# A change to a kernel

A Trainium2 kernel in raw Bass. Each change is traced through the code before it is run; then its result is given, and at the end why.

## The inputs

From the reference program:

~~~python
D_MODEL = 1024
BATCH = 1
SEQ = 512
DEPTH = 2
GRID_W = 64
CTX_LEN = 256
N_MIXERS = 2
N_CONV_LAYERS = (DEPTH + 1) // 2
N_ATTN_LAYERS = DEPTH // 2
CONV_WIDTH = 31
HEAD_DIM = 64
N_HEADS = D_MODEL // HEAD_DIM
N_KV_HEADS = N_HEADS // 4
GQA_GROUP = N_HEADS // N_KV_HEADS
QKV_DIM = (N_HEADS + 2 * N_KV_HEADS) * HEAD_DIM
WINDOW = 128
BLOCK = 128
ROPE_BASE = 10000.0
D_FF = 2816
FFN_CONV_WIDTH = 3
EPS = 1e-6
NEG = -1e30
DEPTH_2 = 1
MIX_WIDTH = D_MODEL
ATTN_HEADS = 6
ATTN_KV_HEADS = 2
ATTN_GROUP = ATTN_HEADS // ATTN_KV_HEADS
ATTN_WIDTH = ATTN_HEADS * HEAD_DIM
ATTN_KV_WIDTH = ATTN_KV_HEADS * HEAD_DIM
BLOCK_Q = 128
N_BUCKETS = 32
MAX_EXACT = N_BUCKETS // 2
MAX_DISTANCE = WINDOW
RWKV_HEADS = 6
RWKV_HEAD_DIM = 64
RWKV_WIDTH = RWKV_HEADS * RWKV_HEAD_DIM
D_DECAY_LORA = 32
D_AAA_LORA = 32
D_MV_LORA = 16
D_GATE_LORA = 64
RWKV_SHIFT_COLS = 3 * RWKV_WIDTH + D_DECAY_LORA + D_AAA_LORA + D_GATE_LORA
MEM_TOKENS = 256
MEM_HEADS = 4
CONV_WIDTH_2 = 3
def setup_inputs(seed=0):
    out = dict(first_inputs(seed))
    for name, value in second_inputs(seed + 1).items():
        if name != "x":
            out[name + "_2"] = value
    return out
def setup_inputs(seed=0):
    import zlib
    import numpy as np
    out = dict(_drawn_inputs(seed))
    spreads = {}
    factors = {'norm1_g': 3.09,
     'conv_b_pw1': 8.0,
     'conv_b_dw': 4.605,
     'conv_ln_g': 2.749,
     'conv_ln_b': 7.936,
     'conv_b_pw2': 4.519,
     'attn_sink': 64.0,
     'ffn_b_dw': 4.151,
     'attn_q_norm_2': 5.678,
     'attn_k_norm_2': 5.225,
     'attn_sinks_2': 41.488,
     'rwkv_w2_2': 8.394,
     'rwkv_k_k_2': 26.946,
     'rwkv_ln_b_2': 33.91,
     'mem_norm_g_2': 6.989,
     'mem_q_norm_2': 8.0,
     'mem_k_norm_2': 8.0,
     'conv_b_2': 11.91,
     'rel_bias_2': 4.381,
     'rwkv_a2_2': 3.026,
     'rwkv_k_a_2': 4.545,
     'rwkv_ln_w_2': 6.387,
     'ffn_norm_g_2': 2.743}
    for name, (base, spread) in spreads.items():
        noise = np.random.default_rng([zlib.crc32(name.encode()), seed]).standard_normal(out[name].shape)
        drawn = base * np.exp(spread * noise) if base else spread * noise
        out[name] = jnp.asarray(drawn.astype(out[name].dtype))
    for name, factor in factors.items():
        out[name] = (out[name] * factor).astype(out[name].dtype)
    return out
~~~

## The kernel

This version passes the check below. Parts that the changes do not touch are left out, as marked.

~~~python
from contextlib import ExitStack
import concourse.bass as bass
from concourse import mybir
import numpy as np
P = 128
D = 1024
KD = D // P
SEQ = 512
CTX = 256
TOK = SEQ + CTX
DFF = 2816
FT = DFF // P
HALF = FT // 2
HD = 64
# ... lines 15 to 31 left out
LEVELS = 6
def done(n):
    return n + LEAD
# ... lines 35 to 52 left out
STREAMS += [("qkv", 12, 8), ("wo", 8, 8)]
# ... lines 54 to 89 left out
    before = np.where(k >= q, 0.0, NEG).astype(np.float32)
    after = np.where(k <= q, 0.0, NEG).astype(np.float32)
# ... lines 92 to 116 left out
class Program:
    def __init__(self, nc, ctx, A):
# ... lines 119 to 125 left out
        def at(name, offset, shape, dt=F32):
            return nc.alloc_sbuf_tensor_at(name, [P] + shape, dt, offset=offset)
# ... lines 128 to 169 left out
        r_s = region(8 * TOK * 4)
        self.r_s = r_s
        assert self.top <= nc.sbuf_usable_end, (self.top, nc.sbuf_usable_end)
        ln = TOK * 4
        self.n_sq = at("n_sq", r_s, [2, TOK])
        self.n_t = at("n_t", r_s + 2 * ln, [2, TOK])
        self.n_y = at("n_y", r_s + 4 * ln, [2, TOK])
        self.f_a = at("f_a", r_s, [2, TOK])
        self.f_b = at("f_b", r_s + 2 * ln, [2, TOK])
        self.gate = at("gate", r_s + 6 * ln, [2, TOK])
        self.mod_t = at("mod_t", r_s + 6 * ln, [2, P])
        self.x_rows = at("x_rows", r_g, [6, D])
        self.p_rows = at("p_rows", r_g + 6 * D * 4, [PT, P])
        self.m_rows = at("m_rows", r_s + 12288, [2, D])
        self.rt = at("rt", r_s + 20480, [SEQ])
        self.rt0 = at("rt0", r_s + 11264, [SEQ])
# ... lines 186 to 192 left out
        r_tail = r_g + KD * (self.vw + TOK) * 4
        ada_tail = at("ada_tail", r_tail, [2, KD, 256])
        assert r_tail + 2 * KD * 256 * 4 <= r_g + 2 * HALF * TOK * 4
        ada_x = at("ada_x", r_x, [6, KD, 256])
        ada_s = at("ada_s", r_s, [2, KD, 256])
        self.ada_first = [ada_x[:, i, :, :] for i in range(6)] + [ada_tail[:, i, :, :] for i in range(2)]
        self.ada_ring = [ada_tail[:, i, :, :] for i in range(2)] + [ada_s[:, i, :, :] for i in range(2)]
        self.vp = at("vp", r_g, [3, self.vw])
        r_pc = r_g + (3 * self.vw * 4 + 31) // 32 * 32
        self.pc = at("pc", r_pc, [2, TOK])
        self.pt = at("pt", r_pc + 2 * TOK * 4, [PT_RING, TOK])
        assert r_pc + (2 + PT_RING) * TOK * 4 <= r_g + KD * self.vw * 4
        self.cv = at("cv", r_g + KD * self.vw * 4, [KD, TOK])
        o = r_g
        def nxt(name, shape, dt=F32):
            nonlocal o
            t = at(name, o, shape, dt)
            o += int(np.prod(shape)) * 4
            return t
        self.kf = nxt("kf", [2 * SEQ + 2 * P])
        self.q2 = nxt("q2", [8, 2, SEQ], F32R)
        r_k = o
        self.k_hi = nxt("k_hi", [4, TOK], F32R)
        self.k_lo = nxt("k_lo", [4, TOK], F32R)
        self.fr = nxt("fr", [4 * P], F32R)
        self.nsk = nxt("nsk", [16])
        assert o <= r_g + 2 * HALF * TOK * 4, o - r_g
# ... lines 220 to 226 stand in the diff
        assert o <= r_s + 8 * ln
        o = r_s
        self.p2 = nxt("p2", [3, 264])
        self.pt2 = nxt("pt2", [2, 2 * 6 * P])
        assert o <= r_s + 16 * 1024
        o = r_s + 16 * 1024
        self.bias_lo = nxt("bias_lo", [6, 2 * P], F32R)
        k2_lo = [nxt("k2_lo0", [SEQ], F32R), at("k2_lo1", self.mod_rows_at, [SEQ], F32R)]
        self.k2_lo = k2_lo
        assert o <= r_s + 8 * ln
        o = r_g
        self.k2_hi = nxt("k2_hi", [2, SEQ], F32R)
        self.fr2 = nxt("fr2", [2 * P], F32R)
        assert o <= r_g + 2 * 640 * 4
        o = r_g + 2 * 640 * 4
        self.pj_r = at("pj_r", o, [17, SEQ], F32R)
        self.pj = nxt("pj", [17, SEQ])
        r_mkv = o
        self.mkv = nxt("mkv", [4, CTX])
        self.ks = nxt("ks", [3 * P + 2 * P + 4 * P + 7 * P])[:, 0:9 * P + (LEVELS + 1) * HD]
        r_b = o
        self.bias = nxt("bias", [6, 2 * P], F32R)
        self.lw = nxt("lw", [384])
        self.w0b = nxt("w0b", [384])
        r_av = o
        self.av = nxt("av", [3, SEQ])
        assert o <= r_g + 2 * HALF * TOK * 4, o - r_g
# ... lines 254 to 257 left out
        self.tz = at("tz", r_s + 13312, [6, 2 * P])
        o = r_s
# ... lines 260 to 262 left out
        assert o <= r_s + 6 * 512 * 4
        o = r_s + 6 * 512 * 4
        self.ex = nxt("ex", [2, 3, SEQ])
        o = r_s
        self.m4 = nxt("m4", [2, 6, 512])
        assert o <= r_s + 8 * ln
# ... lines 269 to 284 left out
        self.at = at
        self.ps = ctx.enter_context(nc.psum_tensor("ps", [P, 4096], F32))
    def sem(self, name, counting=True):
        return self.ctx.enter_context(self.nc.semaphore(name))
    def pair(self, n, lo=0, hi=TOK):
        return self.ps[:, n * 1024 + lo:n * 1024 + hi]
    def col(self, name, r=0):
        c = COL[name] + r
        return self.prm[:, c:c + 1]
    def col_at(self, name, r):
        return self.prm[:, bass.ds(r + COL[name], 1)]
def chunks(eng, n):
    full = (n - 2) // 4
    if full >= 2:
        with eng.Fori(0, full) as it:
            for u in range(4):
                yield it, u
    else:
        full = 0
    for i in range(4 * full, n):
        yield i // 4, i % 4
def build(nc, A, out, stop=None):
    with ExitStack() as ctx:
        build_in(nc, ctx, A, out, stop)
def build_in(nc, ctx, A, out, stop):
    M = Program(nc, ctx, A)
    sem = M.sem
    ident, ones, head1 = M.kb[:, 0:P], M.kb[:, P:2 * P], M.kb[:, 2 * P:3 * P]
    s_kb = sem("s_kb", False)
    s_cst = sem("s_cst", False)
    s_rows = sem("s_rows", False)
    s_raw = [sem(f"s_raw{i}", False) for i in range(2)]
    s_ada = [sem(f"s_ada{i}", False) for i in range(ADA_FIRST)]
    s_mod = [sem(f"s_mod{i}", False) for i in range(4)]
# ... lines 319 to 324 stand in the diff
    lo_ready = sem("lo_ready")
    tile_done = sem("tile_done")
    evac = sem("evac")
    ada_used = sem("ada_used")
    start_t = sem("start_t")
    start_c = sem("start_c")
    zero_ready = sem("zero_ready")
    sc_ready = sem("sc_ready")
    mod_rows = sem("mod_rows")
    mod_t = sem("mod_t")
    mod_ready = sem("mod_ready")
    sq_ready = sem("sq_ready")
    sq_used = sem("sq_used")
    stat_ready = sem("stat_ready")
    rms_ready = sem("rms_ready")
    rstd_ready = sem("rstd_ready")
    t_ready = sem("t_ready")
    y_ready = sem("y_ready")
    x_ready = sem("x_ready")
    h_ready = sem("h_ready")
    half_tile = sem("half_tile")
    half_h = sem("half_h")
    half_stat = sem("half_stat")
    half_sd = sem("half_sd")
    half_rt = sem("half_rt")
    half_back = sem("half_back")
    half_t = sem("half_t")
    half_y = sem("half_y")
    half_x = sem("half_x")
    rest_r = sem("rest_r")
    rest_t = sem("rest_t")
    rest_y = sem("rest_y")
    gate_ready = sem("gate_ready")
    v_ready = sem("v_ready")
    tap_done = sem("tap_done")
    pool_tap = sem("pool_tap")
    tap_prod = sem("tap_prod")
    cv_ready = sem("cv_ready")
    cv_cent = sem("cv_cent")
    diag_ready = sem("diag_ready")
    pe_taps = sem("pe_taps")
    ln_sd = sem("ln_sd")
    ln_rt = sem("ln_rt")
    ln_back = sem("ln_back")
    mu_ready = sem("mu_ready")
    mid_ready = sem("mid_ready")
    taps_ready = sem("taps_ready")
    silu_ready = sem("silu_ready")
    prod_ready = sem("prod_ready")
    ghi_ready = sem("ghi_ready")
# ... lines 375 to 381 stand in the diff
    att_s = sem("att_s")
    att_m = sem("att_m")
    att_p = sem("att_p")
    att_n = sem("att_n")
    att_t = sem("att_t")
    att_ea = sem("att_ea")
    att_ed = sem("att_ed")
    att_o = sem("att_o")
    att_h = sem("att_h")
    att_x = sem("att_x")
    fr_ready = sem("fr_ready")
    q_sum = sem("q_sum")
    q_hi = sem("q_hi")
    q_lo = sem("q_lo")
    k_lo = sem("k_lo")
    H_STAGE = ["start", "pw2", "down00", "down01", "wo", "down10", "down11", "w_out",
               "down20", "down21"]
    H = {s: 8 * (i + 1) for i, s in enumerate(H_STAGE)}
    order = ["start", "ada", "n10", "pw1", "ln", "pw2", "n20", "ffn0", "n11", "qkv", "attn", "wo",
             "n21", "ffn1", "final", "mix", "w_in", "mixers", "w_out", "ffn2_norm", "ffn2"]
    if stop:
        order = order[:order.index(stop) + 1]
    streams_of = {"pw1": ["pw1"], "pw2": ["pw2"], "qkv": ["qkv"], "wo": ["wo"],
                  "w_in": ["mem_kv", "w_in"], "w_out": ["w_out"]}
    for b in range(3):
        streams_of[f"ffn{b}"] = [f"{d}{b}{hf}" for hf in (0, 1) for d in ("up", "down")]
    used_streams = [s for st in order for s in streams_of.get(st, [])]
    q_end = sum(N_CHUNKS[s] for s in used_streams)
    def rows(ap, kt):
        return ap.rearrange("(kt p) c -> p kt c", p=P)
    w_src = {"pw1": rows(A["conv_w_pw1"][0], 8), "pw2": rows(A["conv_w_pw2"][0], 8),
             "qkv": rows(A["attn_w_qkv"][0], 8), "wo": rows(A["attn_w_o"][0], 8),
# ... lines 414 to 429 left out
    def load_stream(sp, name):
        K, q0 = ROWS_OF[name], Q0[name]
        n, full = N_CHUNKS[name], N_CHUNKS[name] // 4
        def one(it, u):
# ... lines 434 to 437 left out
            sp.wait_ge(lo_ready, done(q0 + 4 * it + u - 1))
            sp.dma_start(M.raw[:, slot, 0:K * P].rearrange("p (k c) -> p k c", c=P),
                         w_src[name][:, :, bass.ds(c, P)]).then_inc(s_raw[slot], 16)
        if full >= 2 and name not in ("qkv", "w_in"):
# ... lines 442 to 446 left out
        for i in range(4 * full, n):
            if name == "qkv" and i == 2:
                sp.wait_ge(tile_done, done(Q0["qkv"]))
# ... lines 450 to 453 left out
    def low_stream(pool, name, first=0, last=None):
        K, q0 = ROWS_OF[name], Q0[name]
        n, full = N_CHUNKS[name], N_CHUNKS[name] // 4
        def one(it, u):
            slot = (q0 + u) % 2
            pool.wait_ge(hi_ready, done(q0 + 4 * it + u + 1))
            pool.tensor_tensor(M.w_lo[:, slot, 0:K * P], M.raw[:, slot, 0:K * P],
                               M.w_hi[:, slot, 0:K * P].bitcast(F32), ALU.subtract).then_inc(lo_ready, 1)
# ... lines 462 to 473 left out
    AFTER = {"up00": "n20", "qkv": "n11", "up10": "n21"}
    def low_rest(pool, name):
        K, q0 = ROWS_OF[name], Q0[name]
        for it, u in peeled_chunks(pool, N_CHUNKS[name]):
# ... lines 478 to 481 left out
            pool.tensor_tensor(M.w_lo[:, slot, 0:K * P], M.raw[:, slot, 0:K * P],
                               M.w_hi[:, slot, 0:K * P].bitcast(F32), ALU.subtract).then_inc(lo_ready, 1)
# ... lines 484 to 507 left out
    def tile_products(pe, name, u, t0, tn, k, at=None, ends=None):
# ... lines 509 to 513 left out
        at = t0 if at is None else at
# ... lines 515 to 519 left out
    def chunk_start(pe, name, it, u):
        q0 = Q0[name]
        pe.wait_ge(lo_ready, done(q0 + 4 * it + u + 1))
# ... lines 523 to 575 left out
        at = {"pw2": (2, 7), "down01": (0, 5), "wo": (0, 5)}[name]
# ... lines 577 to 626 left out
    def start_sp(sp):
        sp.dma_start(M.kb[:, :], A["k_base"]).then_inc(s_kb, 16)
        sp.wait_ge(zero_ready, done(1))
        for name, r in PARAM_ROWS:
            src = A[name]
            if name.endswith("norm_2") and r == 1:
                c = COL[name]
                for half in (0, 1):
                    sp.dma_start(M.p_rows[c % P:c % P + 1, c // P, half * HD:(half + 1) * HD], src)\
# ... lines 636 to 665 left out
    def pw1_sp(sp):
        def w(i):
# ... lines 668 to 670 left out
            if i >= 2:
                sp.wait_ge(lo_ready, done(q0 + i - 1))
# ... lines 673 to 719 left out
    def start_act(act):
# ... lines 721 to 729 left out
        act.wait_ge(zero_ready, done(2))
# ... lines 731 to 741 left out
        at = mods_at(g) + n % 4 // 2 * P
# ... lines 743 to 770 left out
    def group_act(act, g, layer, column):
# ... lines 772 to 774 left out
        rows_ = M.mod_rows[:, g % 4 * 256:(g % 4 + 1) * 256]
        act.activation(rows_, M.ps[:, mods_at(g):mods_at(g) + 256], ACT.Copy).then_inc(mod_rows, 1)
# ... lines 777 to 779 left out
        at = layer * 6 * D + column
        dst = mod_dram[:, at:at + 1024].rearrange("s (j q c) -> s q j c", j=2, q=4)
        for q in range(4):
            act.dma_start(dst[:, q, :, :], rows_[32 * q:32 * q + 2, :].rearrange("s (j c) -> s j c", j=2))\
# ... lines 784 to 791 left out
    def taps_pe(pe, j):
        pe.wait_ge(v_ready, done(j + 1))
        pe.wait_ge(diag_ready, done(j + 1))
# ... lines 795 to 858 left out
    NORM_Q = {"n10": 0, "ln": Q0["pw2"], "n20": Q0["up00"], "n11": Q0["qkv"], "n21": Q0["up10"]}
# ... lines 860 to 903 left out
    def square_act(act, name, n):
        before = sums_before(name)
# ... lines 906 to 912 left out
        if n == 0:
# ... lines 914 to 916 left out
            if name == "n21":
                act.wait_ge(att_x, done(16))
# ... lines 919 to 955 left out
        at = part_cols(norm, part)[0]
# ... lines 957 to 981 left out
    def half_low_dve(dve, norm, k):
# ... lines 983 to 985 left out
        dve.scalar_tensor_tensor(out=M.x_lo[:, k, t0:t1], in0=half_ps(norm, k), scalar=half_scale(norm, 0, k)[1],
                                 in1=M.x_hi[:, k, t0:t1].bitcast(F32), op0=ALU.add, op1=ALU.subtract).then_inc(half_x, 1)
# ... lines 988 to 1002 left out
    def rest_high_act(act, norm, k):
        t0, t1 = PARTS[norm][1]
        act.wait_ge(rest_t, done(8 * SPLIT.index(norm) + k + 1))
# ... lines 1006 to 1011 left out
    def rest_pool(pool, norm):
        t0, t1 = PARTS[norm][1]
        ni = SPLIT.index(norm)
        def low(k):
            pool.wait_ge(rest_y, done(8 * ni + k + 1))
            pool.tensor_tensor(M.x_lo[:, k, t0:t1], M.n_y[:, k % 2, t0:t1], M.x_hi[:, k, t0:t1].bitcast(F32),
                               ALU.subtract).then_inc(x_ready, 1)
        pool.wait_ge(rest_r, done(ni + 1))
        for k in range(KD):
            wait_h(pool, norm, k, 1)
            pool.tensor_tensor(rest_tile(norm, k), M.h[:, k, t0:t1], rest_root(norm), ALU.mult).then_inc(rest_t, 1)
# ... lines 1023 to 1102 left out
    mix_stat, mix_t, mix_sd = sem("mix_stat"), sem("mix_t"), sem("mix_sd")
    ffn2_stat, ffn2_sd = sem("ffn2_stat"), sem("ffn2_sd")
    scaled = sem("scaled")
# ... lines 1106 to 1123 left out
    def parts_dve(dve, X, k):
        t0, t1 = X.cols
        dve.wait_ge(X.high, done(k + 1))
        dve.scalar_tensor_tensor(out=X.lo[:, k, :], in0=M.h[:, k, t0:t1], scalar=X.gain(k),
                                 in1=X.hi[:, k, :].bitcast(F32), op0=ALU.mult, op1=ALU.subtract).then_inc(X.x, 1)
# ... lines 1129 to 1155 left out
    def mix_stats_act(act):
        act.wait_ge(mix_t, done(1))
# ... lines 1158 to 1163 left out
    def mix_stats_dve(dve):
# ... lines 1165 to 1167 left out
        dve.tensor_tensor(M.rt0[:, :], odd(3), M.rt0[:, :], ALU.add).then_inc(mix_t, 1)
# ... lines 1169 to 1212 left out
    def norm_dve(dve, name):
# ... lines 1214 to 1225 left out
        def low(k):
            dve.wait_ge(y_ready, done(8 * i + k + 1))
            dve.tensor_tensor(M.x_lo[:, k, 0:w], M.n_y[:, k % 2, 0:w], M.x_hi[:, k, 0:w].bitcast(F32),
                              ALU.subtract).then_inc(x_ready, 1)
# ... lines 1230 to 1235 left out
    def prime(eng, sems):
        for s_ in sems:
            eng.drain().then_inc(s_, LEAD)
# ... lines 1239 to 1250 left out
    h_count = {"start": "start", "ada": "start", "n10": "start", "pw1": "start", "ln": "start", "pw2": "pw2",
               "n20": "pw2", "ffn0": "down01", "n11": "down01", "qkv": "down01", "attn": "down01", "wo": "wo",
# ... lines 1253 to 1271 left out
    M.rows_out_t = rows_out
# ... lines 1273 to 1279 left out
    def pw1_dve(dve):
# ... lines 1281 to 1290 left out
        dve.wait_ge(zero_ready, done(3))
        gated(0)
        for j in range(8):
# ... lines 1294 to 1309 left out
            dve.wait_ge(pool_tap, done(SUMS * (j + 1)))
            dve.tensor_tensor(M.pair(j % 2), M.pc[:, j % 2, :], M.pair(j % 2), ALU.add).then_inc(tap_done, 1)
    SUMS = POOL_TAPS - 1
    def tap_act(act, j, n):
# ... lines 1314 to 1318 left out
        elif m >= PT_RING:
            act.wait_ge(pool_tap, done(m - PT_RING + 1))
# ... lines 1321 to 1323 left out
        for t0, t1, at in ((0, SEQ, VLAT), (SEQ, TOK, VCTX)):
            ins = act.activation(dst[:, t0:t1], M.vp[:, j % 3, at - PAD + tap:at - PAD + tap + t1 - t0], ACT.Identity,
                                 scale=M.prm[:, c:c + 1], bias=0.0)
        ins.then_inc(tap_prod, 1)
    def sum_pool(pool, j, n):
        m = SUMS * j + n - 1
        acc = M.pc[:, j % 2, :]
        pool.wait_ge(tap_prod, done(POOL_TAPS * j + n + 1))
        if n > 1:
            pool.wait_ge(pool_tap, done(m))
        pool.tensor_tensor(acc, acc, M.pt[:, m % PT_RING, :], ALU.add).then_inc(pool_tap, 1)
# ... lines 1335 to 1421 left out
    def diag_pool(pool, j):
# ... lines 1423 to 1427 left out
        ins.then_inc(diag_ready, 1)
# ... lines 1429 to 1498 left out
    def up_act(act, b, hf, w):
# ... lines 1500 to 1502 left out
        for i in range(2 * HALF):
# ... lines 1504 to 1510 left out
            if b == 2:
                act.wait_ge(scaled, done(g + (1 - 4 * HALF)))
# ... lines 1513 to 1524 left out
    def up_dve(dve, b, hf, w):
# ... lines 1526 to 1529 left out
        for it, u in chunks(dve, 2 * HALF):
            if b == 2:
# ... lines 1532 to 1534 left out
                if u % 2:
                    ins.then_inc(scaled, 1)
# ... lines 1537 to 1558 left out
            dve.tensor_tensor(g_lo[:, bass.ds(j, 1), 0:w], M.pair(pb, 0, w),
                              g_hi[:, bass.ds(j, 1), 0:w].bitcast(F32), ALU.subtract).then_inc(g_ready, 1)
# ... lines 1561 to 1609 left out
        def __init__(self, scores, nk, parts, place, at=0, sink=None):
# ... lines 1611 to 1643 left out
    def att_pe(pe, X, first=None):
# ... lines 1645 to 1652 left out
        def turn(u):
            x = X.units[u]
            pe.wait_ge(att_n, done(X.u0 + u + 1))
            for m, (k0, nk, _) in enumerate(x.parts):
                j = X.piece[u] + m
                if j >= 3:
# ... lines 1659 to 1661 left out
                    else:
                        pe.wait_ge(att_ed, done(X.ed0 + count))
# ... lines 1664 to 1667 left out
        def values(g, quarter):
            grp, e = X.groups[g], X.last[g]
            if quarter == 0:
                pe.wait_ge(att_ea, done(X.ea0 + X.brought_a[e]))
                pe.wait_ge(att_ed, done(X.ed0 + X.brought_d[e]))
                if g:
                    pe.wait_ge(att_x, done(X.g0 + g))
# ... lines 1675 to 1703 left out
    def att_dve(dve, X):
        n_u = len(X.units)
        def negated(u):
# ... lines 1707 to 1710 left out
            if x.sink:
                dve.tensor_scalar(M.sm_neg[:, b:b + 1], M.sm_max[:, b:b + 1], -SCALE, x.sink[1], ALU.mult, ALU.min)\
                    .then_inc(att_m, 1)
            else:
                dve.tensor_scalar(M.sm_neg[:, b:b + 1], M.sm_max[:, b:b + 1], -SCALE, None, ALU.mult).then_inc(att_m, 1)
        def inverse(u):
# ... lines 1717 to 1724 left out
            dve.tensor_scalar(p, p, M.sm_rd[:, b:b + 1], None, ALU.mult).then_inc(att_n, 1)
        def low(g):
            grp = X.groups[g]
            dve.wait_ge(att_h, done(X.g0 + g + 1))
            dve.tensor_tensor(grp.lo, grp.acc, grp.hi.bitcast(F32), ALU.subtract).then_inc(att_x, 1)
        for u in range(n_u + LOW):
# ... lines 1731 to 1734 left out
            if 0 <= u - OUT_D < n_u:
                bring_out(dve, dve.tensor_copy, X, u - OUT_D, "D", att_t, att_ed)
            for g in X.groups_at(u, LOW):
                low(g)
    def att_act(act, X):
        n_u = len(X.units)
        def exps(u):
            x, b = X.units[u], u % 4
            act.wait_ge(att_m, done(X.u0 + u + 1))
            if u >= 3:
                act.wait_ge(att_t, done(X.t0 + X.turned[u - 3]))
            if x.sink:
                act.activation(M.sm_e[:, b:b + 1], M.sm_neg[:, b:b + 1], ACT.Exp, scale=1.0, bias=x.sink[0])
            act.activation(X.p[:, u % 3, 0:x.nk], M.pair(u % 2, x.at, x.at + x.nk), ACT.Exp, scale=SCALE,
                           bias=M.sm_neg[:, b:b + 1], accum_out=M.sm_sum[:, b:b + 1])
            act.drain().then_inc(att_p, 1)
        def copy(dst, src):
            return act.activation(dst, src, ACT.Copy)
        def high_part(g):
            grp = X.groups[g]
            act.wait_ge(att_o, done(X.g0 + g + 1))
            act.activation(grp.hi, grp.acc, ACT.Copy).then_inc(att_h, 1)
        for u in range(n_u + LOW):
            if u < n_u:
                exps(u)
            if 0 <= u - OUT_A < n_u:
                bring_out(act, copy, X, u - OUT_A, "A", att_t, att_ea)
            for g in X.groups_at(u, HIGH):
                high_part(g)
    kf_cos, kf_sin = M.kf[:, 0:SEQ], M.kf[:, SEQ:2 * SEQ]
    kf_mask = 2 * SEQ
    def qkv_segs(it, u):
        return LAT if not isinstance(it, int) or 4 * it + u < 8 else BOTH
    QUARTERS = [slice(32 * i, 32 * i + 32) for i in range(4)]
    def rope_ps(n):
        return M.pair((Q0["qkv"] + n) % 4, SEQ, 2 * SEQ)
    def qkv_ps(n, t0=0, t1=SEQ):
# ... lines 1772 to 1778 stand in the diff
            act.wait_ge(q_sum, done(n + 1))
# ... lines 1780 to 1795 stand in the diff
                keys_high(2)
                keys_high(3)
            act.wait_ge(tile_done, done(q0 + n + 1))
            if 8 <= n < 10:
                act.activation(M.k_[:, n - 8, SEQ:TOK], qkv_ps(n, SEQ, TOK), ACT.Copy)
            if n < 10:
# ... lines 1802 to 1807 stand in the diff
                act.activation(M.fr[:, 2 * P:4 * P], M.kf[:, kf_mask:kf_mask + 2 * P], ACT.Copy).then_inc(fr_ready, 1)
            if 2 <= n < 10:
                split(n - 2)
            if n == 9:
                keys_high(0)
                keys_high(1)
    def qkv_pe(pe):
        first_two_halves(pe, "qkv", "n11", 1)
        for n in range(12):
            if n >= 4:
                if n < 8:
                    pe.wait_ge(q_lo, done(n - 3))
                else:
                    pe.wait_ge(q_lo, done(min(n - 3, 8)))
            if n >= 12 - 2:
                pe.wait_ge(evac, done(Q0["qkv"] + n - 1))
            if n == 8:
                pe.wait_ge(x_ready, done(8 * (NN["n11"] + 1)))
            if n >= 2:
                products(pe, "qkv", n // 4, n % 4, qkv_segs(n // 4, n % 4))
            if n == 2:
                pe.wait_ge(half_sd, done(2 * SPLIT.index("n11") + 2))
            if n == 3:
                pe.wait_ge(rest_r, done(SPLIT.index("n11") + 1))
    def qkv_dve(dve):
        dve.wait_ge(s_kf, 16)
        def low(n):
            dve.wait_ge(q_hi, done(n + 1))
# ... lines 1836 to 1848 stand in the diff
            dve.wait_ge(rope_r, done(n + 1))
# ... lines 1850 to 1856 stand in the diff
            else:
                dve.tensor_tensor(M.k_[:, n - 8, 0:SEQ], rope_ps(n), M.gate[:, n % 2, 0:SEQ], ALU.add).then_inc(rope_c, 1)
            if n == 5:
# ... lines 1860 to 1867 stand in the diff
            for c in range(2):
                at = 2048 + t * 256 + c * P
                mm = pe.transpose(M.ps[:, at:at + P], M.v_[:, c, t * P:(t + 1) * P], ident)
        mm.then_inc(turn_t, 1)
    def values_turned_act(act):
        act.wait_ge(turn_t, done(1))
        act.activation(M.vt, M.ps[:, 2048:2048 + 1536].rearrange("p (t c) -> p t c", c=256), ACT.Copy).then_inc(turn_c, 1)
    def groups1():
        eye_r = M.fr[:, 0:P]
        before, after = M.fr[:, 2 * P:3 * P], M.fr[:, 3 * P:4 * P]
        out_ = []
        for g in range(4):
            for i in range(4):
                lo, hi = max(i - 1, 0), min(i + 1, 3)
                nb = (hi - lo + 1) * P
                nk = CTX + nb
                heads = []
                for r in range(4):
                    q = M.q2[:, 2 * g + r // 2, r % 2, i * P:(i + 1) * P]
                    h = 4 * g + r
                    at = SEQ - nb
                    scores = [(at, nb, q, M.k_hi[:, g, lo * P:(hi + 1) * P], True),
                              (at, nb, q, M.k_lo[:, g, lo * P:(hi + 1) * P], False)]
                    if lo < i:
                        scores.append((at, P, eye_r, before, False))
                    if hi > i:
                        scores.append((SEQ - P, P, eye_r, after, False))
                    scores += [(SEQ, CTX, q, M.k_hi[:, g, SEQ:TOK], True), (SEQ, CTX, q, M.k_lo[:, g, SEQ:TOK], False)]
                    def place(pt, r=r):
                        return pt.rearrange("p (t r k) -> p t r k", r=4, k=P)[:, :, r, :]
                    heads.append(Unit(scores, nk, [(0, nb, "A"), (nb, CTX, "A")], place, at,
                                      (M.sinks[:, h:h + 1], M.nsk[:, h:h + 1])))
                def products(pt, g=g, tiles=list(range(lo, hi + 1)) + [4, 5]):
                    pt4 = pt.rearrange("p (t r k) -> p t r k", r=4, k=P)
                    for n, t in enumerate(tiles):
                        for a in (0, 1):
                            yield (M.ps[a * HD:(a + 1) * HD, OUT_BANK * 512:OUT_BANK * 512 + 2 * P]
                                   .rearrange("p (c k) -> p c k", c=2),
                                   M.vt[:, t, g * HD:(g + 1) * HD], pt4[:, n, a::2, :], n == 0, n == len(tiles) - 1)
                t_ = slice(i * P, (i + 1) * P)
                out_.append(Group(heads, products,
                                  M.ps[:, OUT_BANK * 512:OUT_BANK * 512 + 2 * P].rearrange("p (c k) -> p c k", c=2),
                                  M.x_hi[:, 2 * g:2 * g + 2, t_], M.x_lo[:, 2 * g:2 * g + 2, t_]))
        return out_
    ATT1 = Attention(groups1(), M.p1, M.pt1, (0, 0, 0, 0, 0))
# ... lines 1913 to 1919 stand in the diff
        att_dve(dve, ATT1)
    def wo_dve(dve):
        q0 = Q0["wo"]
        def piece(n):
            m = PIECES[n][0]
            piece_dve(dve, "wo", n, M.mods[:, 48 + 16 + m, 0:1])
        for m in range(6):
            dve.wait_ge(tile_done, done(q0 + m + 1))
            o = M.h[:, m, 0:SEQ]
            dve.scalar_tensor_tensor(out=o, in0=M.pair((q0 + m) % 4, 0, SEQ), scalar=M.mods[:, 48 + 16 + m, 0:1],
                                     in1=o, op0=ALU.mult, op1=ALU.add).then_inc(evac, 1)
            dve.drain().then_inc(h_ready, 1)
            early_dve(dve, "wo", m)
        tail_dve(dve, "wo", piece)
    class Steps:
        def __init__(self, name, names):
            self.sem, self.names, self.next = sem(name), names, 0
        def after(self, eng, name):
            eng.wait_ge(self.sem, done(self.names.index(name) + 1))
        def mark(self, ins, name):
            assert self.names[self.next] == name, (self.names[self.next], name)
            self.next += 1
            ins.then_inc(self.sem, 1)
    N4, C3 = range(4), range(3)
    def tensor_steps(n):
        last = {e: [f"{s}{n - 1}" for s in x] if n else [] for e, x in
                {-1: ["x0a"], 0: ["ua"], 1: ["x0b"], 2: ["ub"], 3: ["s", "y"], 5: ["yt"]}.items()}
        out_ = [f"mat0{n}", f"mat1{n}"] + last[-1] + [f"m00{n}", f"m01{n}"] + last[0]
# ... lines 1948 to 1977 left out
    V_S = Steps("step_v", ["fr", "head6", "head7", "head0", "head1", "qlo0", "head2", "qlo1", "head3", "qlo2", "y7", "head4",
                           "y8", "head5", "qlo4", "y9", "qlo5", "y10", "mklo", "y11", "y12", "y13", "klo", "y14",
                           "y15", "y16", "blo"] + [f"z{n}" for n in N4]
                + ["rk0", "roots", "rk1", "kn0", "bonus0", "abc0", "rk2", "kn1", "bonus1", "abc1", "kn2", "bonus2", "abc2"]
                + ["ezs"]
                + [x for n in N4 for x in vector_steps(n)] + ["lo2", "var3", "yn3", "y33", "lo3"])
    P_S = Steps("step_p", [f"{x}{c}" for c in C3 for x in ("kk", "sq")] + [f"lv{e}{gr}{n}" for n in N4 for e in range(1, LEVELS) for gr in (0, 1)])
# ... lines 1985 to 2056 left out
        V_S.mark(dve.scalar_tensor_tensor(out=x if i in (3, 6, 7) else odd(r, w), in0=x, scalar=M.col(gain),
                                          in1=odd(r, w), op0=ALU.mult, op1=ALU.mult), f"head{i}")
    def q_a(i, rows_):
        return M.pj_r[rows_, i if i < 4 else 11 + i, :].rearrange("p (a b) -> p a b", a=2)
    def q_b(i, rows_):
        if i < 4:
            return M.h_r[rows_, 2 * i:2 * i + 2, SEQ:TOK]
        return M.x_hi[rows_, 2 * i - 4:2 * i - 2, SEQ:TOK]
    UP, LO = slice(0, HD), slice(HD, P)
    def q_ps(i, rows_):
        return odd(head_tile(i)[3])[rows_, :].rearrange("p (a b) -> p a b", a=2)
# ... lines 2068 to 2071 left out
    def q_low(dve, i):
        S_S.after(dve, f"qhi{i}")
        dve.tensor_tensor(q_a(i, LO), q_ps(i, UP), q_a(i, UP).bitcast(F32), ALU.subtract)
        V_S.mark(dve.tensor_tensor(q_b(i, UP), q_ps(i, LO), q_b(i, LO).bitcast(F32), ALU.subtract), f"qlo{i}")
# ... lines 2076 to 2178 left out
    def w_in_dve(dve):
# ... lines 2180 to 2194 left out
        for p in range(17):
# ... lines 2196 to 2203 left out
            if p == 0:
                S_S.after(dve, "fr")
                V_S.mark(dve.scalar_tensor_tensor(out=M.sk2[HD:P, :, :], in0=M.sinks[HD:P, 16:22].unsqueeze(2)
                                                  .to_broadcast([HD, 6, 2]), scalar=1.0 / (HD * SCALE),
                                                  in1=M.sk2[HD:P, :, :].bitcast(F32), op0=ALU.mult, op1=ALU.subtract), "fr")
# ... lines 2209 to 2214 left out
            if p == 10:
                S_S.after(dve, "mkhi")
                for b in (0, 1):
                    ins = dve.tensor_tensor(M.x_lo[:, 2 * b:2 * b + 2, SEQ:TOK], halves(odd(b)),
                                            M.x_hi[:, 2 * b:2 * b + 2, SEQ:TOK].bitcast(F32), ALU.subtract)
# ... lines 2220 to 2223 left out
            if p == 13:
                S_S.after(dve, "khi")
                for g in (0, 1):
                    ins = dve.tensor_tensor(M.k2_lo[g][:, :], odd(g), M.k2_hi[:, g, :].bitcast(F32), ALU.subtract)
                V_S.mark(ins, "klo")
            if p == 16:
                S_S.after(dve, "bhi")
                for n in range(3):
                    ins = dve.scalar_tensor_tensor(out=M.bias_lo[:, 2 * n:2 * n + 2, :], in0=halves(odd(BIAS_BANK[n])),
                                                   scalar=1.0 / SCALE, in1=M.bias[:, 2 * n:2 * n + 2, :].bitcast(F32),
                                                   op0=ALU.mult, op1=ALU.subtract)
                V_S.mark(ins, "blo")
        add_previous(16)
    def groups2():
        out_ = []
        for i in range(4):
# ... lines 2240 to 2242 left out
            for hh in range(6):
# ... lines 2244 to 2246 left out
                q = (q_a, q_b)[hh % 2](c, slice(0, P))[:, i // 2, i % 2 * P:(i % 2 + 1) * P]
# ... lines 2248 to 2264 left out
            t_ = slice(i * P, (i + 1) * P)
# ... lines 2266 to 2268 left out
        for hh in range(4):
            rows_ = slice(HD * (hh % 2), HD * (hh % 2) + HD)
            heads = []
            for i in range(4):
                def place(pt, i=i):
                    return pt[:, 0:8 * P].rearrange("p (t r k) -> p t r k", r=4, k=P)[:, :, i, :]
                q = (q_a, q_b)[hh % 2](4 + hh // 2, slice(0, P))[:, i // 2, i % 2 * P:(i % 2 + 1) * P]
                heads.append(Unit([(0, CTX, q, M.x_hi[:, hh, SEQ:TOK], True), (0, CTX, q, M.x_lo[:, hh, SEQ:TOK], False)],
                                  CTX, [(0, CTX, "AD"[i % 2])], place))
            def products(pt, hh=hh, rows_=rows_):
                for t in range(2):
                    yield (M.ps[rows_, OUT_BANK * 512:OUT_BANK * 512 + SEQ],
                           M.pj[:, 3, t * 256 + hh * HD:t * 256 + (hh + 1) * HD], pt[:, t * SEQ:(t + 1) * SEQ],
                           t == 0, t == 1)
            out_.append(Group(heads, products, M.ps[rows_, OUT_BANK * 512:OUT_BANK * 512 + SEQ],
                              M.x_hi[rows_, 6 + hh // 2, 0:SEQ], M.x_lo[rows_, 6 + hh // 2, 0:SEQ]))
# ... lines 2285 to 2299 left out
    def rw_pre_dve(dve):
# ... lines 2301 to 2303 left out
        P_S.after(dve, "sq2")
        def keys(c):
            S_S.after(dve, f"a{c}")
            dve.tensor_scalar(M.dd[:, :], a_t[c], 1.0, M.col("rwkv_k_a_2", c), ALU.subtract, ALU.mult)
# ... lines 2308 to 2343 left out
    def rw_pre_act(act):
# ... lines 2345 to 2364 left out
        def exps(c):
# ... lines 2366 to 2369 left out
            for n in N4:
                t = slice(n * P, (n + 1) * P)
# ... lines 2372 to 2389 left out
    def rw_pre_pe(pe):
        P_S.after(pe, "sq2")
# ... lines 2392 to 2398 left out
        pe.wait_ge(att_x, done(ATT2.after_all()[1]))
# ... lines 2400 to 2449 left out
    def head_rows(hh):
        return slice(HD * (hh % 2), HD * (hh % 2) + HD)
    def by_parity(hh):
        at = (6 + hh % 2) * 512 + (hh // 2) * HD
# ... lines 2454 to 2462 left out
    def level(eng, n, e, gr):
        hs = slice(3 * gr, 3 * gr + 3)
        return eng.tensor_tensor(M.lv[:, hs, :], M.m4[:, n % 2, hs, 0:HD],
                                 k_level(e).unsqueeze(1).to_broadcast([P, 3, HD]), ALU.mult)
    def rw_pre_pool(pool):
        pool.wait_ge(evac, done(Q0["w_out"]))
        for c in C3:
            P_S.mark(pool.tensor_scalar(M.kk[:, c, :], k_t[c], M.col("rwkv_k_k_2", c), zero_col, ALU.mult, ALU.add), f"kk{c}")
            P_S.after(pool, f"kk{c}")
            P_S.mark(pool.tensor_tensor(M.kk_sq[:, c, :], M.kk[:, c, :], M.kk[:, c, :], ALU.mult), f"sq{c}")
    def rw_pool(pool):
        for n in N4:
            for e in range(1, LEVELS):
                for gr in (0, 1):
# ... lines 2477 to 2480 left out
                    P_S.mark(level(pool, n, e, gr), f"lv{e}{gr}{n}")
    HALVES = (slice(0, HD), slice(HD, P))
    def rw_pe(pe):
        def mats(n):
            t = slice(n * P, (n + 1) * P)
            t0, t1 = slice(n * P, n * P + HD), slice(n * P + HD, (n + 1) * P)
# ... lines 2487 to 2512 left out
        def level_times_inv(n, e, gr, hs):
            P_S.after(pe, f"lv{e}{gr}{n}")
# ... lines 2515 to 2532 left out
        def tokens(n, q_):
            t = slice(n * P, (n + 1) * P)
# ... lines 2535 to 2542 left out
        def x0(n, half):
            b = HALVES[half]
            if half == 0:
# ... lines 2546 to 2550 left out
            t = slice(n * P + half * HD, n * P + half * HD + HD)
            for c in C3:
                pair_ = (2 * c, 2 * c + 1)
                for hh in pair_:
                    mm = pe.matmul(by_parity(hh)[b, :], M.m4[:, n % 2, hh, 2 * P + half * HD:2 * P + half * HD + HD],
                                   M.tok[:, 2, hh * HD:(hh + 1) * HD], start=True, stop=(n == 0 and half == 0))
                for hh in pair_ if n else ():
                    r = head_rows(hh)
                    mm = pe.matmul(by_parity(hh)[b, :], kk_t[c][r, t], M.z[r, c, :], start=False, stop=(half == 0))
                for hh in pair_ if half else ():
                    mm = pe.matmul(by_parity(hh)[b, :], M.m4[:, n % 2, hh, HD:P],
                                   M.u[:, hh * HD:(hh + 1) * HD], start=False, stop=True)
            T_S.mark(mm, f"x0{'ab'[half]}{n}")
        def u(n, half):
            b = HALVES[half]
            S_S.after(pe, f"x0{'ab'[half]}{n}")
# ... lines 2567 to 2569 left out
            T_S.mark(mm, f"u{'ab'[half]}{n}")
# ... lines 2571 to 2583 left out
        def y(n):
            S_S.after(pe, f"ub{n}")
            t = slice(n * P, (n + 1) * P)
# ... lines 2587 to 2629 left out
        for half in (0, 1):
            x0(3, half)
            u(3, half)
# ... lines 2633 to 2650 left out
    def rw_act(act):
        def x0(n, half):
            b = HALVES[half]
            T_S.after(act, f"x0{'ab'[half]}{n}")
            for p in (0, 1):
                ins = act.activation(of_parity(M.x0[b, :], p), heads(bank(6 + p, 192)[b, :]), ACT.Copy)
            S_S.mark(ins, f"x0{'ab'[half]}{n}")
        def u(n, half):
            b = HALVES[half]
            T_S.after(act, f"u{'ab'[half]}{n}")
            S_S.mark(act.activation(M.u[b, :], bank(6)[b, :], ACT.Copy), f"u{'ab'[half]}{n}")
# ... lines 2662 to 2697 left out
        for half in (0, 1):
            x0(3, half)
            u(3, half)
        for step in (deviation, turned, high_part):
            step(3)
    def rw_dve(dve):
        eye3 = k_eye.unsqueeze(1).to_broadcast([P, 3, HD])
        def masked(n, gr):
            hs = slice(3 * gr, 3 * gr + 3)
# ... lines 2707 to 2712 left out
        def inv_start(n, gr):
            hs = slice(3 * gr, 3 * gr + 3)
# ... lines 2715 to 2719 left out
        def inv_sums(n, e, gr):
            hs = slice(3 * gr, 3 * gr + 3)
# ... lines 2722 to 2767 left out
        def low_part(n):
            S_S.after(dve, f"hi{n}")
            V_S.mark(dve.tensor_tensor(M.x_lo[:, 3:6, n * P:(n + 1) * P], M.y1[:, :, :],
                                       M.x_hi[:, 3:6, n * P:(n + 1) * P].bitcast(F32), ALU.subtract), f"lo{n}")
        of_last = {3: (variance,), 4: (normed, state), 5: (gated,)}
        for n in N4:
            if n == 0:
                S_S.after(dve, "zero")
            if n == 1:
                dve.wait_ge(zero_ready, done(4))
# ... lines 2778 to 2791 left out
    def w_out_dve(dve):
        q0 = Q0["w_out"]
        def final(m):
            o = M.h[:, m, 0:SEQ]
            dve.scalar_tensor_tensor(out=o, in0=o, scalar=M.col("final_g", m), in1=M.r1[:, :], op0=ALU.mult, op1=ALU.mult)
        final(0)
        for m in range(8):
            if m < 7:
                final(m + 1)
            dve.drain()
            dve.wait_ge(tile_done, done(q0 + m + 1))
            o = M.h[:, m, 0:SEQ]
            dve.tensor_tensor(o, M.pair((q0 + m) % 4, 0, SEQ), o, ALU.add).then_inc(evac, 1)
            dve.drain().then_inc(h_ready, 1)
            early_dve(dve, "w_out", m)
        early_dve(dve, "w_out", 8)
    M.n_param_dma = count_param_dmas()
    block = ctx.enter_context(nc.Block())
    @block.sync
    def _(sp):
        prime(sp, [])
        start_sp(sp)
        ada_first_load(sp, range(ADA_BY_ACT, ADA_FIRST))
        for name in used_streams:
            if name == "pw1":
                pw1_sp(sp)
            else:
                load_stream(sp, name)
# ... lines 2820 to 2826 stand in the diff
        pool.memset(M.one[:, 2:3], 0.0)
        pool.memset(M.one[:, 3:4], EPS * EPS)
        pool.memset(M.one[:, 4:8], 0.0)
        pool.memset(M.pick6[:, :], 0.0)
        pool.drain()
        pool.memset(M.pick6[:, 5:6], 1.0)
        pool.memset(M.pick[:, :], 0.0)
        pool.drain()
        pool.memset(M.pick[:, 3:4], 1.0)
        pool.drain().then_inc(zero_ready, 1)
        pool.memset(M.sc32[:, :, :], 0.0).then_inc(zero_ready, 1)
        pool.wait_ge(start_c, done(3 + KD))
        pool.memset(M.vp[:, :, :], 0.0).then_inc(zero_ready, 1)
        for name in used_streams:
            if name in AFTER:
# ... lines 2842 to 2847 stand in the diff
                rw_pre_pool(pool)
                V_S.after(pool, "abc2")
                pool.memset(M.u[:, :], 0.0)
                pool.memset(M.m4[:, 1, :, :], 0.0).then_inc(zero_ready, 1)
                rw_pool(pool)
                low_stream(pool, name, 2, 8)
                continue
            if name == "pw1":
                pw1_pool(pool)
            elif name != "pw2":
                low_stream(pool, name)
    @block.scalar
    def _(act):
        prime(act, [mod_rows, hi_ready, start_c, sc_ready, sq_ready, rms_ready, ln_sd, half_sd, half_y, rest_r, rest_y, y_ready, gate_ready, cv_ready,
                    mid_ready, silu_ready, ghi_ready, f_res, mem_ready, MIX.high, MIX.sq, MEMO.high, MEMO.sq, FFN2.high, FFN2.sq, mix_sd,
                    ffn2_sd, turn_c, rope_r, fr_ready, q_hi, att_p, att_ea, att_h, S_S.sem])
        rows_load(act)
        ada_first_load(act, range(ADA_BY_ACT))
        act.wait_ge(zero_ready, done(1))
        start_act(act)
        for st in order:
            if st == "final":
                tables_act(act)
            if st == "ffn2_norm":
                ffn2_stats_act(act)
            if st == "ffn1":
                mem_load_act(act)
            if st in NN and st not in SPLIT:
# ... lines 2876 to 2889 left out
            if st == "qkv":
# ... lines 2891 to 2902 left out
    def _(pe):
        prime(pe, [ln_back, half_tile, half_stat, half_back, pe_taps, mod_t, tile_done, ada_used, start_t, stat_ready, mu_ready, mem_t, out_t, mix_stat, ffn2_stat, turn_t, att_s, att_t, att_o, T_S.sem])
        start_pe(pe)
        for st in order:
# ... lines 2907 to 2918 left out
                V_S.after(pe, "blo")
                att_pe(pe, ATT2)
                rw_pre_pe(pe)
                rw_pe(pe)
            if st == "w_out":
                w_out_pe(pe)
            if st == "pw1":
                pw1_pe(pe)
            if st == "pw2":
                stream_pe(pe, "pw2", lambda it, u: BOTH, norm="ln")
            if st == "qkv":
                qkv_pe(pe)
            if st == "attn":
                attn_pe(pe)
            if st == "wo":
                pe.wait_ge(att_x, done(16))
                stream_pe(pe, "wo", lambda it, u: LAT)
            if st in ("ffn0", "ffn1", "ffn2"):
                b, segs = int(st[3]), BOTH if st == "ffn0" else LAT
                for hf in (0, 1):
                    stream_pe(pe, f"up{b}{hf}", lambda it, u: segs, norm=None if hf else ["n20", "n21", FFN2][b],
                              between=(lambda: ffn2_stats_pe(pe)) if b == 2 else None)
                    if (b, hf) == (1, 1):
                        down11_pe(pe)
                    else:
                        stream_pe(pe, f"down{b}{hf}", lambda it, u: segs, from_g=HALF * (2 * b + hf + 1))
        finish_pe(pe)
    @block.vector
# ... lines 2947 to 2953 stand in the diff
            if st == "ln":
                mean_dve(dve)
            if st in NN and st not in SPLIT:
                norm_dve(dve, st)
            if st == "w_in":
                w_in_dve(dve)
            if st == "mixers":
                att_dve(dve, ATT2)
                rw_pre_dve(dve)
                rw_dve(dve)
            if st == "w_out":
                w_out_dve(dve)
            if st == "pw1":
                pw1_dve(dve)
                ada_rest_dve(dve)
            if st == "pw2":
                pw2_dve(dve)
            if st == "qkv":
                qkv_dve(dve)
            if st == "attn":
                attn_dve(dve)
            if st == "wo":
                wo_dve(dve)
            if st in ("ffn0", "ffn1", "ffn2"):
                b, w = int(st[3]), TOK if st == "ffn0" else SEQ
                if b == 2:
                    ffn2_stats_dve(dve)
                for hf in (0, 1):
# ... lines 2982 to 3007 left out
~~~

## The check

Each version is built for the chip and then run in the instruction-level simulator with its race detector on. The run must end, and the outputs must be finite and agree with the reference within bounds. A version can fail by a data race, a semaphore race, a deadlock, NaN or inf, wrong values, a read of memory that it has not written, or a refusal by the build. The simulator fills memory that was never written with NaN and refuses most reads of bytes that still belong to an earlier tile. The race detector takes semaphore waits and drains, with what follows from them, as order. Queue order serves between TensorE's matmuls and transposes, except in the row-tile case below; on another engine it does not order a compute instruction's write after an earlier compute instruction's read, whatever the distance. It also counts as data races, when nothing orders them, two engines on one PSUM bank and 32-partition quadrant, reads included; two matmuls from different row tiles of one tiling mode into one bank and quadrant; and two Pool instructions in which different Q7 cores both read or both write the same 16 partitions, the cores being counted from each operand's start partition. A wait on an engine's compute instruction covers its earlier compute instructions. Most reads of SBUF or PSUM bytes last written under another tensor's name are refused, padding included.

## Change 1, to the kernel above

~~~diff
--- before.py
+++ after.py
@@ -220,7 +220,6 @@
         self.v_ = at("v_", r_s + 2 * ln, [2, TOK])
         self.k_ = at("k_", r_s + 4 * ln, [2, TOK])
         self.vt = at("vt", r_x + KD * TOK * 4, [KD, TOK])[:, 0:6, SEQ:TOK]
-        self.qs = at("qs", r_s, [2, SEQ])
         o = self.mod_rows_at
         self.p1 = nxt("p1", [3, 648])
         self.pt1 = nxt("pt1", [2, 5 * 4 * P])
@@ -319,6 +318,7 @@
     s_modt = sem("s_modt", False)
     s_ring = [sem(f"s_ring{i}", False) for i in range(4)]
     s_kf = sem("s_kf", False)
+    s_kd = sem("s_kd", False)
     s_mem = sem("s_mem", False)
     s_out = sem("s_out", False)
     hi_ready = sem("hi_ready")
@@ -375,7 +375,6 @@
     g_ready = sem("g_ready")
     f_res = sem("f_res")
     rope_r = sem("rope_r")
-    rope_u = sem("rope_u")
     rope_c = sem("rope_c")
     turn_t = sem("turn_t")
     turn_c = sem("turn_c")
@@ -1772,7 +1771,6 @@
         return M.pair((Q0["qkv"] + n) % 4, t0, t1)
     def key_rows(g):
         return slice(HD * (g % 2), HD * (g % 2) + HD)
-    BOTH_ROWS = (slice(0, HD), slice(HD, P))
     def qkv_act(act):
         q0 = Q0["qkv"]
         def split(n):
@@ -1780,16 +1778,17 @@
             act.activation(M.q2[0:HD, n, 0, :], rope_ps(n)[0:HD, :], ACT.Copy)
             act.activation(M.q2[HD:P, n, 1, :], rope_ps(n)[HD:P, :], ACT.Copy).then_inc(q_hi, 1)
         def crossed(n):
-            if n >= 2:
-                act.wait_ge(rope_u, done(n - 1))
             a, b = QUARTERS[0:2]
-            act.activation(M.qs[a, n % 2, :], qkv_ps(n)[b, :], ACT.Copy)
-            act.activation(M.qs[b, n % 2, :], qkv_ps(n)[a, :], ACT.Copy).then_inc(rope_r, 1)
+            act.activation(rope_ps(n)[a, :], qkv_ps(n)[b, :], ACT.Copy)
+            act.activation(rope_ps(n)[b, :], qkv_ps(n)[a, :], ACT.Copy).then_inc(rope_r, 1)
         def keys_high(g):
             act.wait_ge(rope_c, done(g // 2 + 1))
-            for half in BOTH_ROWS:
-                ins = act.activation(M.k_hi[half, g, :], M.k_[key_rows(g), g // 2, :], ACT.Copy)
-            ins.then_inc(turn_c, 1)
+            act.activation(M.k_hi[key_rows(g), g, :], M.k_[key_rows(g), g // 2, :], ACT.Copy).then_inc(turn_c, 1)
+        def keys_doubled(g):
+            act.wait_ge(turn_c, done(g + 1))
+            act.wait_ge(k_lo, done(g + 1))
+            for k in (M.k_hi, M.k_lo):
+                act.dma_start(k[key_rows(g + 1), g, :].bitcast(F32), k[key_rows(g), g, :].bitcast(F32)).then_inc(s_kd, 16)
         for n in range(12):
             high(act, "qkv", n // 4, n % 4)
             if n == 10:
@@ -1802,6 +1801,9 @@
                 crossed(n)
             else:
                 act.activation(M.v_[:, n % 2, :], qkv_ps(n, 0, TOK), ACT.Copy).then_inc(evac, 1)
+            if n == 10:
+                for g in range(4):
+                    keys_doubled(g)
             if n == 4:
                 act.wait_ge(s_kf, 16)
                 act.activation(M.fr[:, 0:2 * P], M.kb[:, 0:2 * P], ACT.Copy)
@@ -1836,13 +1838,6 @@
             dve.tensor_tensor(M.q2[HD:P, n, 0, :], rope_ps(n)[0:HD, :], M.q2[0:HD, n, 0, :].bitcast(F32), ALU.subtract)
             dve.tensor_tensor(M.q2[0:HD, n, 1, :], rope_ps(n)[HD:P, :], M.q2[HD:P, n, 1, :].bitcast(F32),
                               ALU.subtract).then_inc(q_lo, 1)
-        def keys_low(g):
-            dve.wait_ge(turn_c, done(g + 1))
-            rows_ = key_rows(g)
-            for half in BOTH_ROWS:
-                ins = dve.tensor_tensor(M.k_lo[half, g, :], M.k_[rows_, g // 2, :], M.k_hi[rows_, g, :].bitcast(F32),
-                                        ALU.subtract)
-            ins.then_inc(k_lo, 1)
         for n in range(10):
             a, b = QUARTERS[2:4]
             ps = qkv_ps(n)
@@ -1850,7 +1845,7 @@
             dve.tensor_tensor(M.gate[:, n % 2, 0:SEQ], ps, kf_cos, ALU.mult)
             dve.tensor_tensor(rope_ps(n)[a, :], ps[b, :], kf_sin[b, :], ALU.mult)
             dve.tensor_tensor(rope_ps(n)[b, :], ps[a, :], kf_sin[a, :], ALU.mult)
-            dve.tensor_tensor(rope_ps(n)[0:HD, :], M.qs[0:HD, n % 2, :], kf_sin[0:HD, :], ALU.mult).then_inc(rope_u, 1)
+            dve.tensor_tensor(rope_ps(n)[0:HD, :], rope_ps(n)[0:HD, :], kf_sin[0:HD, :], ALU.mult)
             dve.drain().then_inc(evac, 1)
             if n < 8:
                 dve.tensor_tensor(rope_ps(n), rope_ps(n), M.gate[:, n % 2, 0:SEQ], ALU.add).then_inc(q_sum, 1)
@@ -1860,8 +1855,12 @@
                 dve.tensor_scalar(M.nsk[:, :], M.sinks[:, 0:16], -1.0, None, ALU.mult).then_inc(fr_ready, 1)
             if 1 <= n <= 8:
                 low(n - 1)
+    def keys_pool(pool):
         for g in range(4):
-            keys_low(g)
+            rows_ = key_rows(g)
+            pool.wait_ge(turn_c, done(g + 1))
+            pool.tensor_tensor(M.k_lo[rows_, g, :], M.k_[rows_, g // 2, :], M.k_hi[rows_, g, :].bitcast(F32),
+                               ALU.subtract).then_inc(k_lo, 1)
     def values_turned_pe(pe):
         pe.wait_ge(evac, done(Q0["wo"]))
         for t in range(6):
@@ -1913,7 +1912,7 @@
     def attn_pe(pe):
         pe.wait_ge(fr_ready, done(2))
         pe.wait_ge(q_lo, done(8))
-        pe.wait_ge(k_lo, done(4))
+        pe.wait_ge(s_kd, 8 * 16)
         att_pe(pe, ATT1, lambda: values_turned_pe(pe))
     def attn_dve(dve):
         dve.wait_ge(fr_ready, done(2))
@@ -2820,7 +2819,7 @@
         finish_sp(sp)
     @block.gpsimd
     def _(pool):
-        prime(pool, [rest_t, P_S.sem, lo_ready, zero_ready, diag_ready, pool_tap, tap_prod])
+        prime(pool, [k_lo, rest_t, P_S.sem, lo_ready, zero_ready, diag_ready, pool_tap, tap_prod])
         pool.memset(M.p_rows[:, PT - 1, :], 0.0)
         pool.memset(M.one[:, 0:1], EPS)
         pool.memset(M.one[:, 1:2], GN_EPS)
@@ -2842,6 +2841,8 @@
                 low_stream(pool, name, 0, 2)
                 rest_pool(pool, AFTER[name])
                 low_rest(pool, name)
+                if name == "qkv":
+                    keys_pool(pool)
                 continue
             if name == "w_out":
                 low_stream(pool, name, 0, 2)
@@ -2947,7 +2948,7 @@
     def _(dve):
         prime(dve, [ln_rt, half_h, half_rt, half_t, half_x, sq_used, evac, mod_ready, rstd_ready, t_ready, x_ready, h_ready, v_ready, tap_done, cv_cent,
                     taps_ready, prod_ready, g_ready, out_c, MIX.x, MIX.sum, MEMO.x, MEMO.sum, FFN2.x, FFN2.sum,
-                    mix_t, scaled, rope_u, rope_c, q_sum, q_lo, k_lo, att_m, att_n, att_ed, att_x, V_S.sem])
+                    mix_t, scaled, rope_c, q_sum, q_lo, att_m, att_n, att_ed, att_x, V_S.sem])
         dve.wait_ge(start_c, done(3 + KD))
         dve.drain().then_inc(h_ready, 8)
         for st in order:
~~~

### Trace

1. The diff, hunk by hunk.
- `qs` (SBUF at `r_s`, two rows of SEQ) is deleted.
- Semaphore `s_kd` is added, not counting.
- `rope_u` is removed.
- `BOTH_ROWS` is removed, and `qkv_act.crossed(n)` now writes `rope_ps(n)` in PSUM instead of `qs`.
- `keys_high(g)` writes only the rows `key_rows(g)` of `k_hi`. A new `keys_doubled(g)` waits on `turn_c` and `k_lo`, then issues two DMAs on the ACT queue.
- `keys_doubled(0..3)` is called when `n == 10`.
- `keys_low` leaves the DVE.
- The DVE multiply reads `rope_ps(n)[0:HD]` in place, without an increment.
- `keys_pool` is a new Pool function that writes `k_lo`.
- `attn_pe` waits for `s_kd` at 128 instead of `k_lo`.
- The Pool primes `k_lo`. It calls `keys_pool` after `low_rest` for qkv.
- The DVE prime list drops `rope_u` and `k_lo`.

2. Removed names. Does any printed line still use `qs`, `rope_u` or `BOTH_ROWS`? Their printed uses are all in minus lines, among them the wait `done(n - 1)`, its increment, the multiply and the prime entry. `k_lo` is primed with LEAD by the Pool, the engine that now increments it, so its owner and its base moved together.

3. Operand rules of `crossed`. ScalarE may read and write PSUM with 4-byte elements. `qkv_ps(n)` is columns 0..511 of a pair and `rope_ps(n)` is columns 512..1023, the next bank. Partitions 0..31 and 32..63 start on quadrants. The DVE multiply has one PSUM input, `rope_ps(n)[0:HD]`, and one SBUF input, `kf_sin`, within the limit of one PSUM tensor input in the Trainium skill's page "PSUM — Partial Sum Buffer". These are legal.

4. ACT against DVE on the rope bank, n=0. ACT writes quadrants 0 and 1, and the second write ends in `.then_inc(rope_r, 1)`. The DVE's `dve.wait_ge(rope_r, done(n + 1))` stands ahead of every DVE access to this tile. A wait on the second ACT instruction covers the first. The in-place multiply therefore finds data written and ordered.

5. Reuse of a pair after four tiles, n=4. `split(0)` on ACT read `rope_ps(0)`, and `crossed(4)` writes the same bank. Is the write ordered after that read? `split(0)` increments `q_hi`, `low(0)` waits for it and increments `q_lo`, and PE at n=4 does `pe.wait_ge(q_lo, done(n - 3))`, that is done(1). ACT then waits for `tile_done` of tile 4. The chain is complete. At n=9 PE waits for `q_lo` done(6), which covers tile 5, so that trip holds too.

6. Tiles n=8 and n=9, the keys. `qkv_segs` gives BOTH from chunk 8, so the context columns are in the pair as well. ACT runs
`act.activation(M.k_[:, n - 8, SEQ:TOK], qkv_ps(n, SEQ, TOK), ACT.Copy)`
and then, directly under `if n < 10:`, `crossed(n)`.
- The copy reads pair columns 512..767 on partitions 0..127.
- `rope_ps(n)` is `M.pair(..., SEQ, 2 * SEQ)`, columns 512..1023 of the same pair.
- The first instruction of `crossed` writes these on partitions 0..31, the second on 32..63.

The overlap is 256 columns on partitions 0..63. What orders the writes after the read?
- The only wait, `tile_done`, comes before the copy.
- The `rope_u` wait is gone from `crossed`, and no drain stands there.
- The copy itself carries no increment.

Both instructions are on ACT, and the check states that queue order outside TensorE does not order a write after an earlier read, whatever the distance. Before the change `crossed` wrote `qs`, and the DVE wrote the bank only after `rope_r`, whose wait covered the copy. The two accesses are now unordered: a data race at n=8, repeated at n=9.

7. `keys_pool` data. The Pool waits for `turn_c` done(g+1). `keys_high(g)` had waited for `rope_c` done(g//2+1), so the DVE's half of `k_` is complete, and the earlier ACT copy of the context half is covered by `turn_c`. `k_`, `k_hi` and `k_lo` are all in SBUF with equal row ranges (0..63 or 64..127), so the Pool touches no PSUM.

8. `keys_doubled` data. For g=0 the source rows are 0..63 and the target rows 64..127; for g=1 the reverse. `turn_c` and `k_lo` at done(g+1) cover both sources. Two DMAs for each of four g give 8×16 = 128, the value `attn_pe` waits for. Only the full total is used, so completion order does not matter.

9. Does the wait for `k_lo` at n=10 block ACT? The Pool reaches `keys_pool` only after `low_rest(pool, name)`, which runs over all `N_CHUNKS["qkv"]` = 12 chunks. In `low_stream`, chunk c's subtraction waits for `hi_ready` done(c+1) past q0. ACT calls `high(act, "qkv", n // 4, n % 4)` at the top of trip n, so the call for chunk 11 is in trip 11. If `high` serves the chunk it names, ACT sits in trip 10 waiting for `k_lo`, while the Pool waits for chunk 11's high part, which ACT issues only afterwards. That is a cycle. The body of `high` and the wait lines of `low_rest` are left out, so this is strongly suggested but not wholly shown.

10. Weighing. Two faults stand. The write over the context columns in `crossed(8)` is shown fully by printed lines, holds on every schedule, and occurs two trips before the point where ACT would stall on `k_lo`. The cycle at n=10 comes later in the run and rests partly on unseen bodies. The forecast is that the race detector objects first to ACT's write of `rope_ps(8)` against its own earlier read of `qkv_ps(8, SEQ, TOK)`. A hang at n=10 is the second possibility, should the race be reported only at the end of a run.

Verdict before the run: it fails with a data race (chance of passing: 4 in 100).

### Result

The version failed with a data race.

~~~text
RaceCondition: Single-core race (core 0)
WRITE(ps) without proper synchronization with prior op READ(ps) which is Activation instruction #610, but this WRITE is only synchronized with Activation instructions through #603.
Prior Instruction I-3264 : ACT Activation wait:S[tile_done]>=101 out=[dt.float32@k__114_set+512:[[1536, 128], [1, 256]]] in=[dt.float32@ps_set+512:[[4096, 128], [1, 256]], 0, 1, 0] func=ActivationFunctionType.Copy 
Current Instruction I-3265 : ACT Activation out=[dt.float32@ps_set+512:[[4096, 32], [1, 512]]] in=[dt.float32@ps_set+131072:[[4096, 32], [1, 512]], 0, 1, 0] func=ActivationFunctionType.Copy 
~~~

## Trying a fix

Step 6: the READ, Activation #610 (I-3264), is the copy into `M.k_` from pair 0, columns 512..767; I-3265 is the first write of `crossed(8)`, synchronized only through #603. A drain after the copy orders both trips. Step 9's cycle is mended too.

~~~diff
--- before.py
+++ after.py
@@ -1798,9 +1798,10 @@
             if 8 <= n < 10:
                 act.activation(M.k_[:, n - 8, SEQ:TOK], qkv_ps(n, SEQ, TOK), ACT.Copy)
+                act.drain()
             if n < 10:
                 crossed(n)
             else:
                 act.activation(M.v_[:, n % 2, :], qkv_ps(n, 0, TOK), ACT.Copy).then_inc(evac, 1)
-            if n == 10:
+            if n == 11:
                 for g in range(4):
                     keys_doubled(g)
@@ -1857,4 +1858,5 @@
                 low(n - 1)
     def keys_pool(pool):
+        pool.wait_ge(lo_ready, done(Q0["wo"]))
         for g in range(4):
             rows_ = key_rows(g)
@@ -1862,4 +1864,5 @@
             pool.tensor_tensor(M.k_lo[rows_, g, :], M.k_[rows_, g // 2, :], M.k_hi[rows_, g, :].bitcast(F32),
                                ALU.subtract).then_inc(k_lo, 1)
+        pool.wait_ge(k_lo, done(4))
     def values_turned_pe(pe):
         pe.wait_ge(evac, done(Q0["wo"]))
~~~

The drain finishes the context read before `crossed` writes. At n=11 `keys_doubled` follows the last `high`, so the Pool can reach `keys_pool`. Its operands at partition 64 use other Q7 cores than full-height ones; waits on `lo_ready` and `k_lo` separate them. The count `done(Q0["wo"])` equals qkv's last chunk. Remaining risk: the DMA copies of float32r rows and the left-out wait lines. A pass is likelier than not. Chance of passing: 77 in 100.

The patched version passed the check.

The run confirms the drain, which cures the shown race. Moving `keys_doubled` to `n == 11` guesses at the left-out `high` and `low_rest`: "Step 9's cycle is mended too" is unproven, as no run showed a cycle. The move gives up issuing the key copies one trip earlier. It may be more order than needed, and so may the Pool's wait for `k_lo`. The Pool's wait for `lo_ready` answers the Q7-core hazard, which no run showed. None was tested alone, and the patched version was not run on a chip.

## Why change 1 failed

The deciding rule is the stated check: outside TensorE, queue order does not order a write after an earlier read. In the passing kernel `crossed` wrote `qs` in SBUF, and the DVE wrote the bank only after `rope_r`, whose wait covers the copy. Whether a chip would be harmed is unclear: the Trainium skill gives ScalarE a strict FIFO queue and says back-to-back ACTIVATEs overlap by about 93 ns.

The trace in hindsight. Step 6 decided it. Its repeat at n=9 did not show, as the check stopped at n=8.

Step 10 says "Two faults stand", which is more than was shown. The cycle of step 9 rests on the left-out body of `high`, taken to serve the chunk it names, and on the left-out waits of `low_rest`. The patched version moved `keys_doubled` along with the other edits, so its pass does not show that the call at `n == 10` would have hung.

Step 7 missed a likely further fault, which step 10 therefore does not count. For odd `g` the operands of `keys_pool` start at partition 64, so Q7 cores 0..3 serve partitions 64..127, which cores 4..7 serve in the 128-partition subtractions of `low_rest`. The stated check counts that as a race unless it is ordered, and no printed line of the failing version orders it after the last of those subtractions. The patched version waits for `lo_ready` before the loop and for `k_lo` after it. No message shows this fault, so it is inferred.

The run also leaves the in-place DVE multiply and the wait for `s_kd` at 8 × 16 = 128 unchanged, as steps 4 and 8 held.

To carry over. When a change moves an instruction's output to other bytes, in SBUF or PSUM, list the earlier reads of those bytes, including ones by the same engine and ones made only on some trips such as 8 and 9. Outside TensorE, look for a wait or a drain, or a chain of them, that orders each read before the new write.
